# A change to a kernel

A Trainium2 kernel in Tile for eight cores. Each change is traced through the code before it is run; then its result is given, and at the end why.

## The inputs

From the reference program:

~~~python
D_MODEL = 1024
BATCH = 1
SEQ = 1024
DEPTH = 1
SSD_HEADS = 16
SSD_HEAD_DIM = 64
SSD_INNER = SSD_HEADS * SSD_HEAD_DIM
SSD_GROUPS = 2
SSD_STATE = 128
SSD_BC = SSD_GROUPS * SSD_STATE
SSD_CONV = 4
SSD_CONV_DIM = SSD_INNER + 2 * SSD_BC
SSD_CHUNK = 128
DT_MIN = 0.001
DT_MAX = 0.1
ATT_HEADS = 16
ATT_KV_HEADS = 4
ATT_HEAD_DIM = 64
ATT_INNER = ATT_HEADS * ATT_HEAD_DIM
IDX_HEADS = 8
IDX_DIM = 64
TOPK_MAX = 256
Q_BLOCK = 128
MIX_WIDTH = SSD_INNER + ATT_INNER
IN_SPLITS = (SSD_INNER, SSD_CONV_DIM, SSD_HEADS,
             ATT_INNER, ATT_KV_HEADS * ATT_HEAD_DIM, ATT_KV_HEADS * ATT_HEAD_DIM,
             IDX_HEADS * IDX_DIM, IDX_DIM, IDX_HEADS)
D_IN_PROJ = sum(IN_SPLITS)
D_FF = 2816
FFN_CONV = 3
LN_EPS = 1e-5
RMS_EPS = 1e-5
DEEPNORM_ALPHA = (2 * DEPTH) ** 0.25
DEEPNORM_BETA = (8 * DEPTH) ** -0.25
kernel_name = "hymba_ssd_dsa_convffn_deepnorm"
_first_inputs = setup_float32
_narrow_inputs = setup_float32
~~~

## The kernel

This version passes the check below. Parts that the changes do not touch are left out, as marked.

~~~python
import concourse.bass as bass
from concourse import mybir
from concourse.masks import make_identity
BF = mybir.dt.bfloat16
F32 = mybir.dt.float32
I8 = mybir.dt.int8
I16 = mybir.dt.int16
I32 = mybir.dt.int32
ALU = mybir.AluOpType
ACTF = mybir.ActivationFunctionType
AX = mybir.AxisListType
RG = [list(range(8))]
ALPHA = 2.0 ** 0.25
NEG = -1.0e30
INVIS = -1.875
INVIS_KEY = -0x3FF0
SC_SCALE = 2.0 ** -60
TOPK = 256
MASK8 = -128.0
DMA_DEPTH = 3
def input_shard_spec():
    return {"x": (None, ("core_a", "core_b", "hbm"), None)}
def kernel(tc, ins, outs):
    nc = tc.nc
    V, S, G, PE, SP = nc.vector, nc.scalar, nc.gpsimd, nc.tensor, nc.sync
# ... lines 26 to 33 left out
    with es:
        const = es.enter_context(tc.sbuf_pool(name="const", bufs=1))
# ... lines 36 to 40 left out
        def ps1(shape, dt=F32, tag="ps1"):
            return psA.tile(shape, dt, name=tag, tag=tag)
        def ps2(shape, dt=F32):
            return psB.tile(shape, dt, name="ps2", tag="ps2")
        def wslot(name="wslot"):
            return wpool.tile([128, 8192], BF, name=name, tag="wslot", bufs=8)
        def f4(name):
            return work.tile([128, 1024], F32, name=name, tag="f4", bufs=3)
        def b2(name, dt=BF):
            return work.tile([128, 1024], dt, name=name, tag="b2", bufs=5)
        class Carve:
            def __init__(self, t):
                self.t, self.o = t, 0
            def take(self, n):
                v = self.t[:, self.o:self.o + n]
                self.o += n
                assert self.o <= 8192
                return v
        ident = const.tile([128, 128], BF, name="ident")
# ... lines 60 to 62 left out
        def sync_after(i, trig):
            tc.add_manual_dep(
                i.ins, trig.ins.name,
                mybir.DependencyInfo(mybir.DependencyClass.Sync, mybir.DependencyReason.DATA),
                reason="bandwidth",
            )
        def order(i, prev):
            tc.add_manual_dep(
                i.ins, prev.ins.name,
                mybir.DependencyInfo(mybir.DependencyClass.NoSync, mybir.DependencyReason.DATA),
                reason="order",
            )
        wq_hist = []
        def wload(dst, src):
            i = SP.dma_start(out=dst, in_=src)
            if wq_hist:
                order(i, wq_hist[-1])
            if len(wq_hist) >= DMA_DEPTH:
                sync_after(i, wq_hist[-DMA_DEPTH])
            wq_hist.append(i)
            return i
        def kview(c0, n):
            return w_in[:, c0:c0 + n].rearrange("(k p) c -> p k c", p=128)
        wA = wslot("wA")[:].rearrange("p (k c) -> p k c", c=1024)
        xTall = wslot("xTall")[:].rearrange("p (r f) -> p r f", f=1024)
# ... lines 88 to 91 left out
        xr = const.tile([128, 1024], BF, name="xr")
# ... lines 93 to 95 left out
        SP.dma_start(out=wA[:, :, 512:1024], in_=kview(4112, 512))
        wload(wBC[:, 0:4, :], kview(2048, 512)[:, 0:4, :])
        pid = SP.partition_id()
        pr1 = const.tile([60, 128], BF, name="pr1")
        pr4 = const.tile([24, 128], BF, name="pr4")
        pr2 = const.tile([88, 128], BF, name="pr2")
        pr3 = const.tile([88, 128], BF, name="pr3")
        hb = const.tile([128, 4, 64], BF, name="hb")
        S.dma_start(out=hb[:, 1, :], in_=ins["idx_k_norm_g"][0].partition_broadcast(128))
        S.dma_start(out=hb[:, 2, :], in_=ins["idx_k_norm_b"][0].partition_broadcast(128))
        nhalf = const.tile([128, 1], F32, name="nhalf")
        V.memset(nhalf[:], -0.5)
        warm = work.tile([128, 1], F32, name="warm")
        def preload(func, prevs):
            i = S.activation(warm[:], nhalf[:], func)
            for p in prevs:
                order(i, p)
            return i
        i_pre = preload(ACTF.Exp, [])
        order(S.dma_start(out=pr1[0:48, :], in_=ins["ssd_conv_w"][0].rearrange("j (t p) -> (j t) p", p=128)), i_pre)
        S.dma_start(out=pr1[48:60, :], in_=ins["ssd_conv_b"][0].rearrange("(t p) -> t p", p=128))
        S.dma_start(out=hb[:, 0, 0:16], in_=ins["dt_bias"][0].partition_broadcast(128))
        S.dma_start(out=hb[:, 0, 16:32], in_=ins["a_log"][0].partition_broadcast(128))
        S.dma_start(out=hb[:, 0, 32:48], in_=ins["d_skip"][0].partition_broadcast(128))
        ones1 = const.tile([1, 128], F32, name="ones1")
        V.memset(ones1[:], 1.0)
        onesm = const.tile([128, 128], BF, name="onesm")
        V.memset(onesm[:], 1.0)
        onesf = const.tile([128, 128], F32, name="onesf")
        V.memset(onesf[:], 1.0)
        pidi = const.tile([1, 1], I32, name="pidi")
        vpid = V.partition_id()
        V.store(pidi[:], vpid)
        pidf1 = const.tile([1, 1], F32, name="pidf1")
# ... lines 130 to 132 left out
        pidf = const.tile([128, 1], F32, name="pidf")
        V.tensor_copy(pidf[:], p_pid[:])
        first = const.tile([128, 1], F32, name="first")
        V.tensor_scalar(out=first[:], in0=pidf[:], scalar1=0.5, scalar2=None, op0=ALU.is_ge)
        t128 = const.tile([128, 1], F32, name="t128")
        V.tensor_scalar(out=t128[:], in0=pidf[:], scalar1=128.0, scalar2=None, op0=ALU.mult)
        def rstd(dst, var_ap, scale, eps):
            tmp = work.tile([128, dst.shape[1]], F32, name="rstmp", tag="rstmp%d" % dst.shape[1])
            V.tensor_scalar(out=tmp[:], in0=var_ap, scalar1=scale, scalar2=eps, op0=ALU.mult, op1=ALU.add)
            G.tensor_tensor(out=dst, in0=tmp[:], in1=nhalf[:].to_broadcast([128, dst.shape[1]]), op=ALU.pow)
        def tcols(src, n, name, chained=False):
            p = ps1([128, n], BF)
            i_t = PE.transpose(p[:], src[0:n, :], ident[0:n, 0:n])
            if chained:
                chain(i_t)
            t = const.tile([128, n], F32, name=name)
            S.copy(t[:], p[:])
            return t
        xT = work.tile([128, 1040], BF, name="xT", tag="xt")[:, 0:1024]
        def keep_warm0(n, prev=None):
            p = ps1([128, 512], tag="px")
            for _ in range(n):
                i = PE.matmul(p[:], ident[:], ident[:].unsqueeze(1).to_broadcast([128, 4, 128]), start=True, stop=True)
                if prev is not None:
                    order(i, prev)
            return i
# ... lines 159 to 162 left out
        V.tensor_copy(xT[:, 512:1024], p_x[:, 4:8, :].rearrange("p a b -> p (a b)"))
        def xk(k):
            return xT[:, k * 128:(k + 1) * 128]
        ssd1 = Carve(wslot("ssd1"))
# ... lines 167 to 169 left out
        LT = LTf.rearrange("p (c l) -> p c l", l=128)
# ... lines 171 to 184 left out
        def allgather(dst, src):
            with tc.collective(replica_groups=RG, shared_outs=[dst], sems=1) as cc:
                (recv,) = cc.sems
                inc = cc.remote_dma_broadcast_einops(dst, src, remote_sem=recv, repeat="R p f -> S p R f")
                cc.wait_inc(recv, inc, acquire=[dst])
                return cc.last_trigger
        def alltoall(dst, src):
            with tc.collective(replica_groups=RG, shared_outs=[dst], sems=1) as cc:
                (recv,) = cc.sems
                inc = cc.remote_dma_broadcast_einops(dst, src, remote_sem=recv, rearrange="R p S f -> S p R f")
                trig = cc.last_trigger
                cc.wait_inc(recv, inc, acquire=[dst])
                return trig
        def exchange(pairs):
            with tc.collective(replica_groups=RG, shared_outs=[d for d, _ in pairs], sems=len(pairs)) as cc:
                incs = [cc.remote_dma_broadcast_einops(d, a, remote_sem=sm, rearrange="R p S f -> S p R f") for (d, a), sm in zip(pairs, cc.sems)]
                for (d, _), n, sm in zip(pairs, incs, cc.sems):
                    cc.wait_inc(sm, n, acquire=[d])
        p_ki = ps1([128, 72])
        for k in range(8):
            i_kim = PE.matmul(p_ki[:], xk(k), wKW[:, k, :], start=(k == 0), stop=(k == 7))
        wi = const.tile([128, 8], F32, name="wi")
        V.tensor_copy(wi[:], p_ki[:, 64:72])
        st = work.tile([128, 6], F32, name="st")
        mv = work.tile([128, 2], F32, name="mv")
        V.bn_stats(st[:], p_ki[:, 0:64])
        V.bn_aggr(mv[:], st[:])
        dsend = const.tile([128, 8, 4], BF, name="dsend")
        drecv = const.tile([128, 8, 4], BF, name="drecv")
# ... lines 214 to 217 left out
        rki = work.tile([128, 1], F32, name="rki")
        rstd(rki[:], mv[:, 1:2], 1.0, 1e-5)
        V.tensor_copy(dsend[:, :, 0:2], p_dt[:])
        V.tensor_tensor(out=dsend[:, :, 2:4], in0=p_dt[:], in1=dsend[:, :, 0:2], op=ALU.subtract)
        kin = work.tile([128, 64], F32, name="kin")
        V.tensor_scalar(out=kin[:], in0=p_ki[:, 0:64], scalar1=mv[:, 0:1], scalar2=rki[:], op0=ALU.subtract, op1=ALU.mult)
        V.tensor_tensor(out=kin[:], in0=kin[:], in1=hb[:, 1, :], op=ALU.mult)
        ki2 = work.tile([128, 2, 64], BF, name="ki2")
        V.tensor_tensor(out=ki2[:], in0=kin[:].unsqueeze(1).to_broadcast([128, 2, 64]),
                        in1=hb[:, 2, :].unsqueeze(1).to_broadcast([128, 2, 64]), op=ALU.add)
        p_kt = ps1([128, 128], BF)
        i_kt = PE.transpose(p_kt[:], ki2[:].rearrange("p a b -> p (a b)"), ident[:])
        ki_send = const.tile([128, 128], BF, name="ki_send")
        i_ki = V.tensor_copy(ki_send[:], p_kt[:])
        kiT = const.tile([128, 8, 128], BF, name="kiT", tag="t2a")
        early = work.tile([128, 4096], BF, name="early", tag="c8")
# ... lines 234 to 238 left out
        pcx = const.tile([128, 5], F32, name="pcx")
        G.tensor_copy(pcx[:].unsqueeze(2), pc1[:].rearrange("p (j t) -> p j t", t=12)[:, :, bass.ds(gp, 1)])
        with tc.collective(replica_groups=RG, shared_outs=[xTall, kiT[:], drecv[:]], sems=3) as cc:
            sem_x, sem_k, sem_d = cc.sems
            inc_k = cc.remote_dma_broadcast_einops(kiT[:], ki_send[:], remote_sem=sem_k, repeat="R p f -> S p R f")
            inc_d = cc.remote_dma_broadcast_einops(drecv[:], dsend[:], remote_sem=sem_d, rearrange="R p S f -> S p R f")
            inc_x = cc.remote_dma_broadcast_einops(xTall, xT, remote_sem=sem_x, repeat="R p f -> S p R f")
            trig_x = cc.last_trigger
            cc.wait_inc(sem_k, inc_k, acquire=[kiT[:]])
            cc.wait_inc(sem_d, inc_d, acquire=[drecv[:]])
            for i in list(range(4, 20)) + list(range(4)):
                j, t = i % 4, i // 4
                wcol = pc1[:, j * 12 + 7 + t:j * 12 + 8 + t] if t else pcx[:, j:j + 1]
                i_pool = G.tensor_scalar(out=dcv[:, i, :], in0=ident[:], scalar1=wcol, scalar2=1.0, op0=ALU.mult, op1=ALU.mult)
                order(i_pool, trig_x)
            wait_x = cc.wait_inc(sem_x, inc_x, acquire=[xTall])
            order(wait_x, i_pool)
        order(G.tensor_scalar(out=xTh[:, :, 0:3], in0=xTall[:, bass.ds(gprev, 1), :].rearrange("p o (k f) -> p (o k) f", f=128)[:, :, 125:128],
                              scalar1=first[:], scalar2=1.0, op0=ALU.mult, op1=ALU.mult), wait_x)
        dtx = work.tile([128, 8, 2], F32, name="dtx")
        order(G.tensor_tensor(out=dtx[:], in0=drecv[:, :, 0:2], in1=drecv[:, :, 2:4], op=ALU.add), wait_x)
        G.tensor_tensor(out=dtx[:], in0=dtx[:], in1=hb[:, 0, bass.ds(gp * 2, 2)].unsqueeze(1).to_broadcast([128, 8, 2]), op=ALU.add)
        dtx = dtx[:].rearrange("p c a -> p (c a)")
        dta = work.tile([128, 16], F32, name="dta")
        dtm = work.tile([128, 16], F32, name="dtm")
        alog = work.tile([128, 2], F32, name="alog")
        G.tensor_scalar(out=dta[:], in0=dtx, scalar1=0.0, scalar2=-2.0, op0=ALU.max, op1=ALU.mult)
        G.tensor_tensor(out=dta[:], in0=dta[:], in1=dtx, op=ALU.add)
        order(G.tensor_copy(alog[:], hb[:, 0, bass.ds(gp * 2 + 16, 2)]), wait_x)
        i_pool = G.tensor_scalar(out=dtm[:], in0=dtx, scalar1=0.0, scalar2=1.0, op0=ALU.max, op1=ALU.mult)
        def wslice(c0):
            t = wsm.take(1024).rearrange("p (k c) -> p k c", c=128)
            return t, wload(t, w_in[:, bass.ds(c0, 128)].rearrange("(k p) c -> p k c", p=128))
        V.memset(qiz, 0.0)
        p_qi = ps1([128, 4, 128], tag="px")
        for ct in range(4):
            for k in range(8):
                i_m = PE.matmul(p_qi[:, ct, :], wA[:, k, 512 + ct * 128:640 + ct * 128], xk(k), start=(k == 0), stop=(k == 7))
                if ct == 0 and k == 0:
                    order(i_m, i_kt)
        i_qz = S.copy(qiz[0:64, :, 0, :], p_qi[0:64])
        V.tensor_copy(qiz[64:128, :, 1, :], p_qi[64:128])
        sync_after(wload(wBC[:, 4:8, :], kview(2048, 512)[:, 4:8, :]), i_qz)
        wXS, _ = wslice(1024 + pid * 128)
        wload(wA[:, :, 0:512], kview(3600, 512))
        wQ, _ = wslice(2576 + pid * 128)
        wZ, _ = wslice(pid * 128)
        dg = b2("dg")
        for h in range(8):
            order(V.tensor_scalar(out=dg[:, h * 128:(h + 1) * 128], in0=ident[:], scalar1=wi[:, h:h + 1], scalar2=SC_SCALE, op0=ALU.mult, op1=ALU.mult), i_ki)
        order(V.tensor_scalar(out=cmask, in0=iot[:], scalar1=t128[:], scalar2=INVIS, op0=ALU.is_gt, op1=ALU.mult), i_ki)
        tri = const.tile([128, 128], F32, name="tri")
        i_tri = V.tensor_scalar(out=tri[:], in0=iot[:, 0:128], scalar1=0.0, scalar2=None, op0=ALU.is_ge)
        order(i_tri, i_ki)
        mneg = const.tile([128, 128], BF, name="mneg")
        order(V.tensor_scalar(out=mneg[:], in0=iot[:, 0:128], scalar1=0.0, scalar2=NEG, op0=ALU.is_lt, op1=ALU.mult), i_ki)
        sel = const.tile([48, 16], BF, name="sel")
        order(V.tensor_tensor(out=sel[:], in0=ident[0:48, 0:16], in1=ident[0:48, 16:32], op=ALU.add), i_ki)
        V.tensor_tensor(out=sel[:], in0=sel[:], in1=ident[0:48, 32:48], op=ALU.add)
        dD = const.tile([128, 2, 64], BF, name="dD")
        i_dD = V.tensor_tensor(out=dD[:], in0=ident[:].rearrange("p (a d) -> p a d", a=2),
                        in1=hb[:, 0, bass.ds(vpid * 2 + 32, 2)].unsqueeze(2).to_broadcast([128, 2, 64]), op=ALU.mult)
        dd_op = i_dD
        order(V.memset(pre[:, 0:3], 0.0), i_ki)
        bsend = xdt.rearrange("p (g s f) -> p g s f", g=2, f=128)
        csend = xw.rearrange("p (g s f) -> p g s f", g=2, f=128)
        ksend = Cpf[0:64, 0:1024].rearrange("p (s f) -> p s f", f=128)
        vsend = Cpf[:, 1024:1536].rearrange("p (s f) -> p s f", f=64)
        p_sc = ps2([128, 1024])
        kiTf = kiT[:].rearrange("p r f -> p (r f)")
        pe_last = i_m
        rl = {}
        def chain(i):
            nonlocal pe_last
            order(i, pe_last)
            pe_last = i
        i_ra = i_rv = None
        class Chained:
            def matmul(self, *a, **k):
                i = PE.matmul(*a, **k)
                chain(i)
                return i
            def transpose(self, *a, **k):
                i = PE.transpose(*a, **k)
                chain(i)
                return i
        PC = Chained()
        def idx_qk(h, hf):
            nonlocal i_ra, i_rv
            p_s = ps1([128, 512], tag="ps1" if h % 2 else "px")
            chain(PE.matmul(p_s[:], qiz[:, h // 2, h % 2, :], kiTf[:, hf * 512:(hf + 1) * 512], start=True, stop=True))
            rl[h, hf] = two.tile([128, 1024], BF, name="relu", tag="pT" if hf else "pr")
            if hf == 0:
                i_ra = S.activation(rl[h, hf][:, 0:512], p_s[:], ACTF.Relu)
            else:
                i_rv = V.tensor_scalar(out=rl[h, hf][:, 0:512], in0=p_s[:], scalar1=0.0, scalar2=None, op0=ALU.max)
# ... lines 335 to 345 left out
        V.tensor_tensor(out=scb[:], in0=p_sc[:], in1=cmask, op=ALU.add)
# ... lines 347 to 349 left out
        V.tensor_scalar(out=u[:], in0=raw, scalar1=-1.0, scalar2=-32768.0, op0=ALU.mult, op1=ALU.add)
        order(dd_op, V.tensor_tensor(out=key[:], in0=raw, in1=u[:], op=ALU.max))
        ta = work.tile([128, 1], F32, name="ta")
        cnt = work.tile([128, 1], F32, name="cnt")
        inc = work.tile([128, 1], F32, name="inc")
        junk = b2("junk")
        V.memset(ta[:], 0.0)
        with tc.high_priority():
# ... lines 358 to 361 left out
            need = work.tile([128, 1], F32, name="need")
            nv = work.tile([128, 1], F32, name="nv")
# ... lines 364 to 373 left out
            mb = const.tile([128, 1024], I8, name="mb")
            i_mb = V.tensor_scalar(out=mb[:], in0=k2[:], scalar1=ta[:], scalar2=MASK8, op0=ALU.is_le, op1=ALU.mult)
        xbcT = work.tile([128, 3, 1024], BF, name="xbcT", tag="t6")
# ... lines 377 to 383 left out
        ea_log = work.tile([128, 2], F32, name="ea_log")
# ... lines 385 to 388 left out
        dt = work.tile([128, 16], F32, name="dt")
        G.tensor_tensor(out=dt[:], in0=dtm[:], in1=dta[:], op=ALU.add)
        dtA = work.tile([128, 16], F32, name="dtA")
        G.tensor_tensor(out=dtA[:].rearrange("p (c a) -> p c a", a=2), in0=dt[:].rearrange("p (c a) -> p c a", a=2),
                        in1=ea_log[:].unsqueeze(1).to_broadcast([128, 8, 2]), op=ALU.mult)
        lnd = work.tile([128, 16], F32, name="lnd")
        G.tensor_scalar(out=lnd[:], in0=dt[:], scalar1=1e-30, scalar2=1.0, op0=ALU.max, op1=ALU.mult)
        i_ln = S.activation(lnd[:], lnd[:], ACTF.Ln)
        i_pre = preload(ACTF.Silu, [i_ln])
        def project(w, hf):
            p = ps1([128, 512])
            for k in range(8):
                PC.matmul(p[:], w[:, k, :], xTall[:, hf * 4:(hf + 1) * 4, k * 128:(k + 1) * 128], start=(k == 0), stop=(k == 7))
            return p
        def proj_xs(hf):
            p = project(wXS, hf)
            S.copy(pre[:, 3 + hf * 512:3 + (hf + 1) * 512], p[:])
        p_a = ps2([128, 2, 16])
        PC.matmul(p_a[:, 0, :], tri[:], dtA[:], start=True, stop=True)
        PC.matmul(p_a[:, 1, :], onesf[:], dtA[:], start=True, stop=True)
        acs = work.tile([128, 16], F32, name="acs")
        nacs = work.tile([128, 16], F32, name="nacs")
        V.tensor_copy(nacs[:], p_a[:, 0, :])
        dte = work.tile([128, 16], F32, name="dte")
        V.tensor_tensor(out=dte[:], in0=nacs[:], in1=p_a[:, 1, :], op=ALU.subtract)
        G.tensor_scalar(out=acs[:], in0=nacs[:], scalar1=-1.0, scalar2=1.0, op0=ALU.mult, op1=ALU.mult)
        acs3 = work.tile([128, 48], BF, name="acs3")
        rem = work.tile([128, 16], F32, name="rem")
        G.tensor_copy(acs3[:, 0:16], acs[:])
        G.tensor_tensor(out=rem[:], in0=acs[:], in1=acs3[:, 0:16], op=ALU.subtract)
        G.tensor_copy(acs3[:, 16:32], rem[:])
        G.tensor_tensor(out=acs3[:, 32:48], in0=rem[:], in1=acs3[:, 16:32], op=ALU.subtract)
        nacs2 = work.tile([128, 16], F32, name="nacs2")
        G.tensor_tensor(out=nacs2[:], in0=nacs[:], in1=lnd[:], op=ALU.add)
        proj_xs(0)
        for bi, dst in enumerate((bsend, csend)):
            p_cv = ps1([128, 2, 128], tag="px" if bi else "ps1")
            for g in range(2):
                t = bi * 2 + g
                for j in range(4):
                    PC.matmul(p_cv[:, g, :], dcv[:, 4 + t * 4 + j, :], bco[:, t, j:j + 128], start=(j == 0), stop=(j == 3))
            for g in range(2):
                t = bi * 2 + g
                i_bcs = S.activation(dst[:, g], p_cv[:, g, :].unsqueeze(1).to_broadcast([128, 4, 128]), ACTF.Silu, bias=pc1[:, 56 + t:57 + t])
                order(i_bcs, i_pre)
        acsT = work.tile([48, 128], BF, name="acsT")
        p_at = ps1([48, 128], BF, tag="px")
        PC.transpose(p_at[:], acs3[:], ident[:])
        V.tensor_copy(acsT[:], p_at[:])
        proj_xs(1)
        p_c0 = ps2([128, 1024])
        for hf in range(2):
            for j in range(4):
                PC.matmul(p_c0[:, hf * 512:(hf + 1) * 512], dcv[:, j, :], pre[:, j + hf * 512:j + hf * 512 + 512], start=(j == 0), stop=(j == 3))
        i_sx = S.activation(xbcT[:, 0, :], p_c0[:], ACTF.Silu, bias=pcx[:, 4:5])
        order(i_sx, i_bcs)
        p_k = ps1([128, 2, 128])
        for t in range(2):
            for k in range(8):
                PC.matmul(p_k[:, t, :], wA[:, k, t * 128:(t + 1) * 128], xk(k), start=(k == 0), stop=(k == 7))
        for t in range(2):
            for hh in range(2):
                S.copy(ksend[:, t * 4 + hh * 2:t * 4 + hh * 2 + 2, :], p_k[hh * 64:(hh + 1) * 64, t, :].unsqueeze(1).to_broadcast([64, 2, 128]))
        p_v = ps1([128, 4, 64], tag="px")
        for k in range(8):
            PC.matmul(p_v[:].rearrange("p a b -> p (a b)"), xk(k), wA[:, k, 256:512], start=(k == 0), stop=(k == 7))
        S.copy(vsend.rearrange("p (n s) f -> p n s f", s=2), p_v[:].unsqueeze(2).to_broadcast([128, 4, 2, 64]))
        kT = const.tile([128, 2, 1024], BF, name="kT")
        order(G.memset(kT[64:128, 0, :], 0.0), i_pool)
        order(G.memset(kT[0:64, 1, :], 0.0), i_pool)
        Vt = const.tile([128, 8, 66], BF, name="Vt")
        V.memset(Vt[:, :, 64:65], 1.0)
        exchange([(xbcT[:, 1, :].rearrange("p (r f) -> p r f", f=128), bsend.rearrange("p g s f -> p (g s) f")), (xbcT[:, 2, :].rearrange("p (r f) -> p r f", f=128), csend.rearrange("p g s f -> p (g s) f")), (kT[0:64, 0, :].rearrange("p (r f) -> p r f", f=128), ksend), (Vt[:, :, 0:64], vsend)])
        order(V.tensor_copy(kT[64:128, 1, :], kT[0:64, 0, :]), i_mb)
        order(S.activation(dte[:], dte[:], ACTF.Exp), i_sx)
        dtw = work.tile([128, 16], F32, name="dtw")
        G.tensor_tensor(out=dtw[:], in0=dte[:], in1=dt[:], op=ALU.mult)
        dec = work.tile([128, 16], F32, name="dec")
        order(S.activation(dec[:], p_a[:, 1, :], ACTF.Exp, scale=-1.0), i_sx)
        G.memset(dec[:, 0:2], 0.0)
        dec8 = f4("dec8")
        G.tensor_copy(dec8[:].rearrange("p (a d c) -> p a d c", a=2, c=8),
                      dec[:].rearrange("p (c a) -> p a c", a=2).unsqueeze(2).to_broadcast([128, 2, 64, 8]))
        qT = const.tile([128, 1024], BF, name="qT")
        def proj_q(hf):
            p = project(wQ, hf)
            S.activation(qT[:, hf * 512:(hf + 1) * 512], p[:], ACTF.Copy, scale=2.0 ** -64)
        exps = []
        def exps_c(a):
            for c4 in range(2):
                p_e = ps1([128, 4, 128], tag="px")
                for cc in range(4):
                    ca = (c4 * 4 + cc) * 2 + a
                    PC.matmul(p_e[:, cc, :], sel[:, ca:ca + 1].to_broadcast([48, 128]), acsT[:], start=True, stop=True)
                exps.append(S.activation(Ex[:, a, c4 * 512:(c4 + 1) * 512], p_e[:].rearrange("p a b -> p (a b)"), ACTF.Exp))
        def exps_l(q4):
            p_l = ps1([128, 4, 128], tag="px")
            PC.matmul(p_l[:], ident[:], mneg[:].unsqueeze(1).to_broadcast([128, 4, 128]), start=True, stop=False, skip_group_check=True)
            for hh in range(4):
                PC.matmul(p_l[:, hh, :], sel[:, q4 * 4 + hh:q4 * 4 + hh + 1].to_broadcast([48, 128]), acsT[:], start=False, stop=True, skip_group_check=True)
            for hh in range(4):
                h = q4 * 4 + hh
                exps.append(S.activation(LT[:, h, :], p_l[:, hh, :], ACTF.Exp, bias=nacs2[:, h:h + 1]))
        def rows(dst, t):
            p_t = ps1([128, 8, 128], BF, tag="px")
            for c in range(8):
                PC.transpose(p_t[:, c, :], xbcT[:, t, c * 128:(c + 1) * 128], ident[:])
            S.copy(dst, p_t[:].rearrange("p a b -> p (a b)"))
        def cb_rows(c4):
            p_cb = ps1([128, 4, 128], tag="px")
            for cc in range(4):
                sl = slice((c4 * 4 + cc) * 128, (c4 * 4 + cc + 1) * 128)
                PC.matmul(p_cb[:, cc, :], xbcT[:, 1, sl], xbcT[:, 2, sl], start=True, stop=True)
            S.copy(cbT[:, c4 * 4:(c4 + 1) * 4, :], p_cb[:])
        LT4 = LT.rearrange("p (c a) l -> p c a l", a=2)
        exps_c(0)
        rows(xrow, 0)
        exps_c(1)
        exps_l(0)
        exps_l(1)
        proj_q(0)
        exps_l(2)
        exps_l(3)
        proj_q(1)
        cb_rows(0)
        cb_rows(1)
        rows(brow, 1)
        G.tensor_tensor(out=xw.rearrange("p (h d) -> p h d", d=64), in0=xrow.rearrange("p (h d) -> p h d", d=64),
                        in1=dtw[:].unsqueeze(2).to_broadcast([128, 16, 64]), op=ALU.mult)
        for a in range(2):
            G.tensor_tensor(out=Cp[:, a, :], in0=Ex[:, a, :], in1=xbcT[:, 2, :], op=ALU.mult)
        for a in range(2):
            order(V.tensor_tensor(out=LT4[:, :, a, :], in0=LT4[:, :, a, :], in1=cbT, op=ALU.mult), i_mb)
        for a in range(2):
            p_st = ps1([128, 64, 8], tag="px")
            for c in range(8):
                PC.matmul(p_st[:, :, c], brow[:, c * 128:(c + 1) * 128], xw[:, c * 128 + a * 64:c * 128 + (a + 1) * 64], start=True, stop=True)
            i_m = V.tensor_tensor_scan(out=incl[:, a].rearrange("p d c -> p (d c)"), data0=dec8[:, a * 512:(a + 1) * 512],
                                       data1=p_st[:].rearrange("p d c -> p (d c)"), initial=0.0, op0=ALU.mult, op1=ALU.add)
            order(i_m, i_mb)
        zs = const.tile([128, 1024], BF, name="zs", tag="t2b")
        p_z = ps2([128, 1024])
        for hf in range(2):
            for k in range(8):
                PC.matmul(p_z[:, hf * 512:(hf + 1) * 512], wZ[:, k, :], xTall[:, hf * 4:(hf + 1) * 4, k * 128:(k + 1) * 128], start=(k == 0), stop=(k == 7))
        tz = f4("tz")
        order(S.activation(tz[:], p_z[:], ACTF.Tanh, scale=0.5), exps[-1])
        order(V.scalar_tensor_tensor(out=zs[:], in0=tz[:], scalar=1.0, in1=p_z[:], op0=ALU.add, op1=ALU.mult), i_mb)
        mall = work.tile([128, 8, 1024], I8, name="mall", tag="c8")
        trig_m = allgather(mall[:], mb[:])
        fcw = ins["ffn_conv_w"][0].rearrange("j (t p) -> (j t) p", p=128)
        SP.dma_start(out=pr4[0:8, :], in_=ins["ln1_g"][0].rearrange("(t p) -> t p", p=128))
        SP.dma_start(out=pr4[8:16, :], in_=ins["ln1_b"][0].rearrange("(t p) -> t p", p=128))
        SP.dma_start(out=pr4[16:24, :], in_=ins["ssd_norm_g"][0].rearrange("(t p) -> t p", p=128))
        SP.dma_start(out=pr2[:], in_=fcw[0:88, :])
        SP.dma_start(out=pr3[0:44, :], in_=fcw[88:132, :])
        SP.dma_start(out=pr3[44:88, :], in_=ins["ffn_conv_b"][0].rearrange("(t p) -> t p", p=128))
        wO = []
        for c in range(2):
            t = wslot()[:].rearrange("p (k c) -> p k c", c=1024)
            for k in range(0, 8, 2):
                wload(t[:, k:k + 2, :], w_out[(c * 8 + k) * 128:(c * 8 + k + 2) * 128, :].rearrange("(k p) c -> p k c", p=128))
            wO.append(t)
        wU, wD = [], []
        def load_up(c):
            nt = 4 if c < 5 else 2
            t = wslot()[:].rearrange("p (k f) -> p k f", f=1024)
            tv = t[:, :, 0:2 * nt * 128].rearrange("p k (b f) -> p k b f", b=2)
            src = w_up.rearrange("(k p) (b f) -> k p b f", p=128, b=2)
            for k in range(8):
                wload(tv[:, k], src[k, :, :, c * 512:c * 512 + nt * 128])
            wU.append(tv)
        def load_dn(c):
            n = 8 if c < 2 else 6
            t = wslot()[:].rearrange("p (k f) -> p k f", f=1024)
            for k in range(0, n, 2):
                wload(t[:, k:k + 2, :], w_dn[(c * 8 + k) * 128:(c * 8 + k + 2) * 128, :].rearrange("(k p) c -> p k c", p=128))
            wD.append(t)
        load_up(0)
        sync_after(wq_hist[-4], trig_m)
        load_up(1)
        load_up(2)
        load_dn(0)
        load_up(3)
        load_up(4)
        pc4 = tcols(pr4, 24, "pc4", True)
        pc2 = tcols(pr2, 88, "pc2", True)
        pc3 = tcols(pr3, 88, "pc3", True)
        rsum = work.tile([128, 16], F32, name="rsum")
        nmax = work.tile([128, 16], F32, name="nmax")
        yaT = work.tile([128, 8, 128], BF, name="yaT", tag="ys")
        items = [(j, a) for j in (2, 7, 3, 6, 4, 5, 1, 0) for a in range(2)]
        a_s, a_t, a_y = {}, {}, {}
        def att_scores(i):
            j, a = items[i]
            n = 128 * (j + 1)
            p_s = ps2([128, 1024])
            for h0 in range(0, n, 512):
                h1 = min(n, h0 + 512)
                PC.matmul(p_s[:, h0:h1], qT[:, j * 128:(j + 1) * 128], kT[:, a, h0:h1], start=True, stop=True)
            c = slice(j * 2 + a, j * 2 + a + 1)
            sm = f4("sm")
            V.tensor_tensor_reduce(out=sm[:, 0:n], in0=p_s[:, 0:n], in1=mall[:, j, 0:n], scale=-(2.0 ** 61), scalar=3.0e38,
                                   op0=ALU.add, op1=ALU.min, accum_out=nmax[:, c])
            pr = two.tile([128, 1024], BF, name="pr", tag="pr")
            S.activation(pr[:, 0:n], sm[:, 0:n], ACTF.Exp, bias=nmax[:, c], scale=-1.0)
            a_s[i] = pr
        def att_transpose(i):
            j, a = items[i]
            pr = a_s.pop(i)
            p_pt = ps1([128, 8, 128], BF, tag="px")
            for t in range(j + 1):
                PC.transpose(p_pt[:, t, :], pr[:, t * 128:(t + 1) * 128], ident[:])
            pT = two.tile([128, 8, 128], BF, name="pT", tag="pT")
            if a == 0:
                V.tensor_copy(pT[:, 0:j + 1, :], p_pt[:, 0:j + 1, :])
            else:
                S.copy(pT[:, 0:j + 1, :], p_pt[:, 0:j + 1, :])
            a_t[i] = pT
        def att_values(i):
            j, a = items[i]
            pT = a_t.pop(i)
            if a == 0:
                a_y[j] = ps1([128, 512])
            p_y = a_y[j][:, 0:132].rearrange("p (a d) -> p a d", a=2)
            for t in range(j + 1):
                PC.matmul(p_y[:, a, 0:65], pT[:, t, :], Vt[:, t, 0:65], start=(t == 0), stop=(t == j))
            if a == 1:
                V.reciprocal(rsum[:, j * 2:j * 2 + 2], p_y[:, :, 64])
                ya = two.tile([128, 2, 64], BF, name="ya", tag="ya")
                V.tensor_tensor(out=ya[:], in0=p_y[:, :, 0:64], in1=rsum[:, j * 2:j * 2 + 2].unsqueeze(2).to_broadcast([128, 2, 64]), op=ALU.mult)
                a_y[j] = (a_y[j], ya)
        def att_out(i):
            j, a = items[i]
            if a == 0:
                return None
            pb, ya = a_y.pop(j)
            p_yt = pb[:, 256:320].bitcast(BF)
            PC.transpose(p_yt, ya[:].rearrange("p a d -> p (a d)"), ident[:])
            return S.copy(yaT[:, j, :], p_yt)
        n_it = len(items)
        att_scores(0)
        att_scores(1)
        ysend = work.tile([128, 1024], BF, name="ysend", tag="ys")
        for hf in range(2):
            p_y = ps1([128, 512])
            PC.matmul(p_y[:], dD[:].rearrange("p a d -> p (a d)"), xbcT[:, 0, hf * 512:(hf + 1) * 512], start=True, stop=False, skip_group_check=True)
            for cc in range(4):
                c = hf * 4 + cc
                sl = slice(cc * 128, (cc + 1) * 128)
                for a in range(2):
                    ps = slice(a * 64, (a + 1) * 64)
                    PC.matmul(p_y[ps, sl], xrow[:, c * 128 + a * 64:c * 128 + (a + 1) * 64], LT[:, c * 2 + a, :], start=False, stop=True, skip_group_check=True)
                    if c:
                        PC.matmul(p_y[ps, sl], incl[:, a, :, c - 1], Cp[:, a, c * 128:(c + 1) * 128], start=False, stop=True, skip_group_check=True)
            V.scalar_tensor_tensor(out=ysend[:, hf * 512:(hf + 1) * 512], in0=p_y[:], scalar=0.5, in1=zs[:, hf * 512:(hf + 1) * 512], op0=ALU.mult, op1=ALU.mult)
        yrS = const.tile([128, 8, 128], BF, name="yrS", tag="t2a")
        alltoall(yrS[:], ysend[:].rearrange("p (s f) -> p s f", s=8))
        sq = b2("sq")
        G.tensor_tensor(out=sq[:], in0=yrS[:].rearrange("p r f -> p (r f)"), in1=yrS[:].rearrange("p r f -> p (r f)"), op=ALU.mult)
        gT = b2("gT")
        G.tensor_tensor(out=gT[:].rearrange("p (r f) -> p r f", r=8), in0=yrS[:], in1=pc4[:, 16:24].unsqueeze(2).to_broadcast([128, 8, 128]), op=ALU.mult)
        rgb = work.tile([128, 2, 128], F32, name="rgb")
        def ssd_norm():
            p_q = ps1([128, 258])
            for g in range(2):
                for t in range(4):
                    PC.matmul(p_q[:, 256 + g:257 + g], sq[:, (g * 4 + t) * 128:(g * 4 + t + 1) * 128], onesm[:, 0:1], start=(t == 0), stop=(t == 3))
            rg = work.tile([128, 2], F32, name="rg")
            rg2 = work.tile([128, 4], BF, name="rg2")
            rstd(rg[:], p_q[:, 256:258], 1.0 / 512, 1e-5)
            G.tensor_copy(rg2[:, 0:2], rg[:])
            G.tensor_tensor(out=rg2[:, 2:4], in0=rg[:], in1=rg2[:, 0:2], op=ALU.subtract)
            return p_q, rg2
        def ssd_scale(p_q, rg2):
            for g in range(2):
                for h in range(2):
                    PC.matmul(p_q[:, g * 128:(g + 1) * 128], rg2[:, h * 2 + g:h * 2 + g + 1].to_broadcast([128, 128]), ident[:], start=(h == 0), stop=(h == 1))
            S.copy(rgb[:], p_q[:, 0:256].rearrange("p (g f) -> p g f", g=2))
            G.tensor_tensor(out=gT[:].rearrange("p (g r f) -> p g r f", g=2, f=128), in0=gT[:].rearrange("p (g r f) -> p g r f", g=2, f=128),
                            in1=rgb[:].unsqueeze(2).to_broadcast([128, 2, 4, 128]), op=ALU.mult)
        for i in range(n_it + 3):
            if i + 2 < n_it:
                att_scores(i + 2)
            if i < n_it:
                att_transpose(i)
            if i >= 2 and 0 <= i - 2 < n_it:
                i_ya = att_out(i - 2)
            if 0 <= i - 1 < n_it:
                att_values(i - 1)
            if i == 6:
                p_qr = ssd_norm()
            if i == 7:
                ssd_scale(*p_qr)
        preload(ACTF.Silu, [i_ya])
        def keep_warm(n):
            p = ps1([128, 512])
            for _ in range(n):
                PC.matmul(p[:], ident[:], wO[1][:, 0, 0:512], start=True, stop=True)
        p_m = [ps2([128, 512]) for _ in range(2)]
        for hf in range(2):
            for t in range(8):
                PC.matmul(p_m[hf][:], gT[:, t * 128:(t + 1) * 128], wO[0][:, t, hf * 512:(hf + 1) * 512], start=(t == 0), stop=False, skip_group_check=True)
        yrA = const.tile([128, 8, 128], BF, name="yrA", tag="t2b")
        trig_a = alltoall(yrA[:], yaT[:])
        load_dn(1)
        sync_after(wq_hist[-4], trig_a)
        load_up(5)
        load_dn(2)
        lnb = work.tile([128, 4, 1024], BF, name="lnb", tag="c8")
        for i, nm in enumerate(("ln1_g", "ln1_b", "ln2_g", "ln2_b")):
            wload(lnb[:, i, :], ins[nm][0].partition_broadcast(128))
        r1 = work.tile([128, 1024], F32, name="r1", tag="r1")
        st2 = work.tile([128, 2, 6], F32, name="st2")
        mv2 = work.tile([128, 2], F32, name="mv2")
        for hf in range(2):
            sl = slice(hf * 512, (hf + 1) * 512)
            for t in range(8):
                PC.matmul(p_m[hf][:], yrA[:, t, :], wO[1][:, t, sl], start=False, stop=(t == 7), skip_group_check=True)
            V.scalar_tensor_tensor(out=r1[:, sl], in0=xr[:, sl], scalar=ALPHA, in1=p_m[hf][:], op0=ALU.mult, op1=ALU.add)
            V.bn_stats(st2[:, hf, :], r1[:, sl])
        V.bn_aggr(mv2[:], st2[:].rearrange("p a b -> p (a b)"))
        rs1 = work.tile([128, 1], F32, name="rs1")
        rstd(rs1[:], mv2[:, 1:2], 1.0, 1e-5)
        zn = b2("zn")
        for hf in range(2):
# ... lines 715 to 717 left out
        hT = work.tile([128, 8, 130], BF, name="hT", tag="xt")
        for hf in range(2):
            p_ht = ps1([128, 4, 128], BF, tag="px" if hf else "ps1")
            for tt in range(4):
                t = hf * 4 + tt
                PC.transpose(p_ht[:, tt, :], zn[:, t * 128:(t + 1) * 128], ident[:])
            for tt in range(4):
                t = hf * 4 + tt
                if hf:
                    V.tensor_scalar(out=hT[:, t, 2:130], in0=p_ht[:, tt, :], scalar1=pc4[:, t:t + 1], scalar2=pc4[:, 8 + t:9 + t], op0=ALU.mult, op1=ALU.add)
                else:
                    i_hT = S.activation(hT[:, t, 2:130], p_ht[:, tt, :], ACTF.Identity, scale=pc4[:, t:t + 1], bias=pc4[:, 8 + t:9 + t])
        hsend = work.tile([128, 16], BF, name="hsend")
        V.tensor_copy(hsend[:].rearrange("p (a b) -> p a b", b=2), hT[:, :, 128:130])
        hall = work.tile([128, 8, 16], BF, name="hall")
        allgather(hall[:], hsend[:])
        prevcore = (vpid + 7) % 8
        V.tensor_scalar(out=hT[:, :, 0:2], in0=hall[:, bass.ds(prevcore, 1), :].rearrange("p o (a b) -> p (o a) b", b=2),
                        scalar1=first[:], scalar2=None, op0=ALU.mult)
        hrow = f4("hrow")
        G.tensor_tensor(out=hrow[:], in0=zn[:], in1=lnb[:, 0, :], op=ALU.mult)
        G.tensor_tensor(out=hrow[:], in0=hrow[:], in1=lnb[:, 1, :], op=ALU.add)
        r2 = r1
        aT = work.tile([128, 22, 128], BF, name="aT", tag="t6")
        p_f = [ps2([128, 512]) for _ in range(2)]
        def cw(j, t):
            i = j * 44 + t
            return pc2[:, i:i + 1] if i < 88 else pc3[:, i - 88:i - 87]
        def down(i, hf):
            PE.matmul(p_f[hf][:], aT[:, i, :], wD[i // 8][:, i % 8, hf * 512:(hf + 1) * 512], start=(i == 0), stop=(i == 21))
        p_us = {}
        def conv_gate(i):
            p_u = p_us[i]
            ub = two.tile([128, 2, 128], F32, name="ub", tag="ub")
            for bb in range(2):
                t = bb * 22 + i
                S.activation(ub[:, bb, :], p_u[:, bb, 2:130], ACTF.Identity, scale=cw(2, t), bias=pc3[:, 44 + t:45 + t])
                V.scalar_tensor_tensor(out=ub[:, bb, :], in0=p_u[:, bb, 1:129], scalar=cw(1, t), in1=ub[:, bb, :], op0=ALU.mult, op1=ALU.add)
                V.scalar_tensor_tensor(out=ub[:, bb, :], in0=p_u[:, bb, 0:128], scalar=cw(0, t), in1=ub[:, bb, :], op0=ALU.mult, op1=ALU.add)
            sg = two.tile([128, 128], F32, name="sg", tag="sg")
            S.activation(sg[:], ub[:, 0, :], ACTF.Silu)
            G.tensor_tensor(out=aT[:, i, :], in0=sg[:], in1=ub[:, 1, :], op=ALU.mult)
# ... lines 760 to 780 left out
        for hf in range(2):
            for i in range(18, 22):
                down(i, hf)
        st3 = work.tile([128, 2, 6], F32, name="st3")
        mv3 = work.tile([128, 2], F32, name="mv3")
        for hf in range(2):
# ... lines 787 to 790 left out
        rs2 = work.tile([128, 1], F32, name="rs2")
        rstd(rs2[:], mv3[:, 1:2], 1.0, 1e-5)
        zo = b2("zo")
        for hf in range(2):
            sl = slice(hf * 512, (hf + 1) * 512)
            V.scalar_tensor_tensor(out=r2[:, sl], in0=r2[:, sl], scalar=mv3[:, 0:1], in1=lnb[:, 2, sl], op0=ALU.subtract, op1=ALU.mult)
        for hf in range(2):
# ... lines 798 to 801 left out
        SP.dma_start(out=out[0].rearrange("(r p) f -> p r f", r=8), in_=every)
~~~

## The check

Each version is built for the chip and then run in the instruction-level simulator with its race detector on. The run must end, and the outputs must be finite and agree with the reference within bounds. A version can fail by a data race, a semaphore race, a deadlock, NaN or inf, wrong values, a read of memory that it has not written, or a refusal by the build. The simulator fills memory that was never written with NaN and refuses most reads of bytes that still belong to an earlier tile. Tile gives a tile its slot at its first write; tiles of one tag take their slots in the order in which the code first writes them, while other ready work may be reordered; a deadlock over slots is found when the kernel is built. The race detector takes semaphore waits and drains, with what follows from them, as order. Queue order serves between TensorE's matmuls and transposes, except in the row-tile case below; on another engine it does not order a compute instruction's write after an earlier compute instruction's read, whatever the distance. It also counts as data races, when nothing orders them, two engines on one PSUM bank and 32-partition quadrant, reads included; two matmuls from different row tiles of one tiling mode into one bank and quadrant; and two Pool instructions in which different Q7 cores both read or both write the same 16 partitions, the cores being counted from each operand's start partition. A wait on an engine's compute instruction covers its earlier compute instructions. Most reads of SBUF or PSUM bytes last written under another tensor's name are refused, padding included.

## Change 1, to the kernel above

~~~diff
--- before.py
+++ after.py
@@ -283,6 +283,13 @@
         wload(wA[:, :, 0:512], kview(3600, 512))
         wQ, _ = wslice(2576 + pid * 128)
         wZ, _ = wslice(pid * 128)
+        fcw = ins["ffn_conv_w"][0].rearrange("j (t p) -> (j t) p", p=128)
+        SP.dma_start(out=pr4[0:8, :], in_=ins["ln1_g"][0].rearrange("(t p) -> t p", p=128))
+        SP.dma_start(out=pr4[8:16, :], in_=ins["ln1_b"][0].rearrange("(t p) -> t p", p=128))
+        SP.dma_start(out=pr4[16:24, :], in_=ins["ssd_norm_g"][0].rearrange("(t p) -> t p", p=128))
+        SP.dma_start(out=pr2[:], in_=fcw[0:88, :])
+        SP.dma_start(out=pr3[0:44, :], in_=fcw[88:132, :])
+        SP.dma_start(out=pr3[44:88, :], in_=ins["ffn_conv_b"][0].rearrange("(t p) -> t p", p=128))
         dg = b2("dg")
         for h in range(8):
             order(V.tensor_scalar(out=dg[:, h * 128:(h + 1) * 128], in0=ident[:], scalar1=wi[:, h:h + 1], scalar2=SC_SCALE, op0=ALU.mult, op1=ALU.mult), i_ki)
@@ -442,24 +449,6 @@
                 PC.matmul(p_c0[:, hf * 512:(hf + 1) * 512], dcv[:, j, :], pre[:, j + hf * 512:j + hf * 512 + 512], start=(j == 0), stop=(j == 3))
         i_sx = S.activation(xbcT[:, 0, :], p_c0[:], ACTF.Silu, bias=pcx[:, 4:5])
         order(i_sx, i_bcs)
-        p_k = ps1([128, 2, 128])
-        for t in range(2):
-            for k in range(8):
-                PC.matmul(p_k[:, t, :], wA[:, k, t * 128:(t + 1) * 128], xk(k), start=(k == 0), stop=(k == 7))
-        for t in range(2):
-            for hh in range(2):
-                S.copy(ksend[:, t * 4 + hh * 2:t * 4 + hh * 2 + 2, :], p_k[hh * 64:(hh + 1) * 64, t, :].unsqueeze(1).to_broadcast([64, 2, 128]))
-        p_v = ps1([128, 4, 64], tag="px")
-        for k in range(8):
-            PC.matmul(p_v[:].rearrange("p a b -> p (a b)"), xk(k), wA[:, k, 256:512], start=(k == 0), stop=(k == 7))
-        S.copy(vsend.rearrange("p (n s) f -> p n s f", s=2), p_v[:].unsqueeze(2).to_broadcast([128, 4, 2, 64]))
-        kT = const.tile([128, 2, 1024], BF, name="kT")
-        order(G.memset(kT[64:128, 0, :], 0.0), i_pool)
-        order(G.memset(kT[0:64, 1, :], 0.0), i_pool)
-        Vt = const.tile([128, 8, 66], BF, name="Vt")
-        V.memset(Vt[:, :, 64:65], 1.0)
-        exchange([(xbcT[:, 1, :].rearrange("p (r f) -> p r f", f=128), bsend.rearrange("p g s f -> p (g s) f")), (xbcT[:, 2, :].rearrange("p (r f) -> p r f", f=128), csend.rearrange("p g s f -> p (g s) f")), (kT[0:64, 0, :].rearrange("p (r f) -> p r f", f=128), ksend), (Vt[:, :, 0:64], vsend)])
-        order(V.tensor_copy(kT[64:128, 1, :], kT[0:64, 0, :]), i_mb)
         order(S.activation(dte[:], dte[:], ACTF.Exp), i_sx)
         dtw = work.tile([128, 16], F32, name="dtw")
         G.tensor_tensor(out=dtw[:], in0=dte[:], in1=dt[:], op=ALU.mult)
@@ -502,17 +491,48 @@
             S.copy(cbT[:, c4 * 4:(c4 + 1) * 4, :], p_cb[:])
         LT4 = LT.rearrange("p (c a) l -> p c a l", a=2)
         exps_c(0)
+        zs = const.tile([128, 1024], BF, name="zs", tag="t2b")
+        p_z = ps2([128, 1024])
+        def proj_z(hf):
+            for k in range(8):
+                PC.matmul(p_z[:, hf * 512:(hf + 1) * 512], wZ[:, k, :], xTall[:, hf * 4:(hf + 1) * 4, k * 128:(k + 1) * 128], start=(k == 0), stop=(k == 7))
+        proj_z(0)
         rows(xrow, 0)
         exps_c(1)
+        proj_z(1)
         exps_l(0)
         exps_l(1)
+        p_k = ps1([128, 2, 128])
+        for t in range(2):
+            for k in range(8):
+                PC.matmul(p_k[:, t, :], wA[:, k, t * 128:(t + 1) * 128], xk(k), start=(k == 0), stop=(k == 7))
+        for t in range(2):
+            for hh in range(2):
+                S.copy(ksend[:, t * 4 + hh * 2:t * 4 + hh * 2 + 2, :], p_k[hh * 64:(hh + 1) * 64, t, :].unsqueeze(1).to_broadcast([64, 2, 128]))
+        p_v = ps1([128, 4, 64], tag="px")
+        for k in range(8):
+            PC.matmul(p_v[:].rearrange("p a b -> p (a b)"), xk(k), wA[:, k, 256:512], start=(k == 0), stop=(k == 7))
+        S.copy(vsend.rearrange("p (n s) f -> p n s f", s=2), p_v[:].unsqueeze(2).to_broadcast([128, 4, 2, 64]))
+        kT = const.tile([128, 2, 1024], BF, name="kT")
+        order(G.memset(kT[64:128, 0, :], 0.0), i_pool)
+        order(G.memset(kT[0:64, 1, :], 0.0), i_pool)
+        Vt = const.tile([128, 8, 66], BF, name="Vt")
+        V.memset(Vt[:, :, 64:65], 1.0)
+        exchange([(xbcT[:, 1, :].rearrange("p (r f) -> p r f", f=128), bsend.rearrange("p g s f -> p (g s) f")), (xbcT[:, 2, :].rearrange("p (r f) -> p r f", f=128), csend.rearrange("p g s f -> p (g s) f")), (kT[0:64, 0, :].rearrange("p (r f) -> p r f", f=128), ksend), (Vt[:, :, 0:64], vsend)])
+        order(V.tensor_copy(kT[64:128, 1, :], kT[0:64, 0, :]), i_mb)
         proj_q(0)
         exps_l(2)
         exps_l(3)
         proj_q(1)
+        tz = f4("tz")
+        S.activation(tz[:], p_z[:], ACTF.Tanh, scale=0.5)
+        order(V.scalar_tensor_tensor(out=zs[:], in0=tz[:], scalar=1.0, in1=p_z[:], op0=ALU.add, op1=ALU.mult), i_mb)
         cb_rows(0)
         cb_rows(1)
         rows(brow, 1)
+        pc4 = tcols(pr4, 24, "pc4", True)
+        pc2 = tcols(pr2, 88, "pc2", True)
+        pc3 = tcols(pr3, 88, "pc3", True)
         G.tensor_tensor(out=xw.rearrange("p (h d) -> p h d", d=64), in0=xrow.rearrange("p (h d) -> p h d", d=64),
                         in1=dtw[:].unsqueeze(2).to_broadcast([128, 16, 64]), op=ALU.mult)
         for a in range(2):
@@ -526,23 +546,8 @@
             i_m = V.tensor_tensor_scan(out=incl[:, a].rearrange("p d c -> p (d c)"), data0=dec8[:, a * 512:(a + 1) * 512],
                                        data1=p_st[:].rearrange("p d c -> p (d c)"), initial=0.0, op0=ALU.mult, op1=ALU.add)
             order(i_m, i_mb)
-        zs = const.tile([128, 1024], BF, name="zs", tag="t2b")
-        p_z = ps2([128, 1024])
-        for hf in range(2):
-            for k in range(8):
-                PC.matmul(p_z[:, hf * 512:(hf + 1) * 512], wZ[:, k, :], xTall[:, hf * 4:(hf + 1) * 4, k * 128:(k + 1) * 128], start=(k == 0), stop=(k == 7))
-        tz = f4("tz")
-        order(S.activation(tz[:], p_z[:], ACTF.Tanh, scale=0.5), exps[-1])
-        order(V.scalar_tensor_tensor(out=zs[:], in0=tz[:], scalar=1.0, in1=p_z[:], op0=ALU.add, op1=ALU.mult), i_mb)
         mall = work.tile([128, 8, 1024], I8, name="mall", tag="c8")
         trig_m = allgather(mall[:], mb[:])
-        fcw = ins["ffn_conv_w"][0].rearrange("j (t p) -> (j t) p", p=128)
-        SP.dma_start(out=pr4[0:8, :], in_=ins["ln1_g"][0].rearrange("(t p) -> t p", p=128))
-        SP.dma_start(out=pr4[8:16, :], in_=ins["ln1_b"][0].rearrange("(t p) -> t p", p=128))
-        SP.dma_start(out=pr4[16:24, :], in_=ins["ssd_norm_g"][0].rearrange("(t p) -> t p", p=128))
-        SP.dma_start(out=pr2[:], in_=fcw[0:88, :])
-        SP.dma_start(out=pr3[0:44, :], in_=fcw[88:132, :])
-        SP.dma_start(out=pr3[44:88, :], in_=ins["ffn_conv_b"][0].rearrange("(t p) -> t p", p=128))
         wO = []
         for c in range(2):
             t = wslot()[:].rearrange("p (k c) -> p k c", c=1024)
@@ -571,14 +576,11 @@
         load_dn(0)
         load_up(3)
         load_up(4)
-        pc4 = tcols(pr4, 24, "pc4", True)
-        pc2 = tcols(pr2, 88, "pc2", True)
-        pc3 = tcols(pr3, 88, "pc3", True)
         rsum = work.tile([128, 16], F32, name="rsum")
         nmax = work.tile([128, 16], F32, name="nmax")
         yaT = work.tile([128, 8, 128], BF, name="yaT", tag="ys")
         items = [(j, a) for j in (2, 7, 3, 6, 4, 5, 1, 0) for a in range(2)]
-        a_s, a_t, a_y = {}, {}, {}
+        a_m, a_s, a_t, a_y, a_p = {}, {}, {}, {}, {}
         def att_scores(i):
             j, a = items[i]
             n = 128 * (j + 1)
@@ -588,7 +590,7 @@
                 PC.matmul(p_s[:, h0:h1], qT[:, j * 128:(j + 1) * 128], kT[:, a, h0:h1], start=True, stop=True)
             c = slice(j * 2 + a, j * 2 + a + 1)
             sm = f4("sm")
-            V.tensor_tensor_reduce(out=sm[:, 0:n], in0=p_s[:, 0:n], in1=mall[:, j, 0:n], scale=-(2.0 ** 61), scalar=3.0e38,
+            a_m[i] = V.tensor_tensor_reduce(out=sm[:, 0:n], in0=p_s[:, 0:n], in1=mall[:, j, 0:n], scale=-(2.0 ** 61), scalar=3.0e38,
                                    op0=ALU.add, op1=ALU.min, accum_out=nmax[:, c])
             pr = two.tile([128, 1024], BF, name="pr", tag="pr")
             S.activation(pr[:, 0:n], sm[:, 0:n], ACTF.Exp, bias=nmax[:, c], scale=-1.0)
@@ -608,22 +610,22 @@
         def att_values(i):
             j, a = items[i]
             pT = a_t.pop(i)
-            if a == 0:
-                a_y[j] = ps1([128, 512])
-            p_y = a_y[j][:, 0:132].rearrange("p (a d) -> p a d", a=2)
+            o = (i // 2) % 2 * 196
+            if i % 4 == 0:
+                a_p[0] = ps1([128, 512])
+            p_y = a_p[0][:, o:o + 132].rearrange("p (a d) -> p a d", a=2)
             for t in range(j + 1):
                 PC.matmul(p_y[:, a, 0:65], pT[:, t, :], Vt[:, t, 0:65], start=(t == 0), stop=(t == j))
             if a == 1:
                 V.reciprocal(rsum[:, j * 2:j * 2 + 2], p_y[:, :, 64])
                 ya = two.tile([128, 2, 64], BF, name="ya", tag="ya")
                 V.tensor_tensor(out=ya[:], in0=p_y[:, :, 0:64], in1=rsum[:, j * 2:j * 2 + 2].unsqueeze(2).to_broadcast([128, 2, 64]), op=ALU.mult)
-                a_y[j] = (a_y[j], ya)
+                a_y[j] = (a_p[0][:, o + 132:o + 196].bitcast(BF), ya)
         def att_out(i):
             j, a = items[i]
             if a == 0:
                 return None
-            pb, ya = a_y.pop(j)
-            p_yt = pb[:, 256:320].bitcast(BF)
+            p_yt, ya = a_y.pop(j)
             PC.transpose(p_yt, ya[:].rearrange("p a d -> p (a d)"), ident[:])
             return S.copy(yaT[:, j, :], p_yt)
         n_it = len(items)
@@ -641,7 +643,8 @@
                     PC.matmul(p_y[ps, sl], xrow[:, c * 128 + a * 64:c * 128 + (a + 1) * 64], LT[:, c * 2 + a, :], start=False, stop=True, skip_group_check=True)
                     if c:
                         PC.matmul(p_y[ps, sl], incl[:, a, :, c - 1], Cp[:, a, c * 128:(c + 1) * 128], start=False, stop=True, skip_group_check=True)
-            V.scalar_tensor_tensor(out=ysend[:, hf * 512:(hf + 1) * 512], in0=p_y[:], scalar=0.5, in1=zs[:, hf * 512:(hf + 1) * 512], op0=ALU.mult, op1=ALU.mult)
+            i_ys = V.scalar_tensor_tensor(out=ysend[:, hf * 512:(hf + 1) * 512], in0=p_y[:], scalar=0.5, in1=zs[:, hf * 512:(hf + 1) * 512], op0=ALU.mult, op1=ALU.mult)
+            order(i_ys, a_m[1])
         yrS = const.tile([128, 8, 128], BF, name="yrS", tag="t2a")
         alltoall(yrS[:], ysend[:].rearrange("p (s f) -> p s f", s=8))
         sq = b2("sq")
@@ -667,6 +670,15 @@
             S.copy(rgb[:], p_q[:, 0:256].rearrange("p (g f) -> p g f", g=2))
             G.tensor_tensor(out=gT[:].rearrange("p (g r f) -> p g r f", g=2, f=128), in0=gT[:].rearrange("p (g r f) -> p g r f", g=2, f=128),
                             in1=rgb[:].unsqueeze(2).to_broadcast([128, 2, 4, 128]), op=ALU.mult)
+        p_m = []
+        def ssd_out(n):
+            for _ in range(n):
+                hf, t = divmod(o_n[0], 8)
+                if t == 0:
+                    p_m.append(ps2([128, 512]))
+                PC.matmul(p_m[hf][:], gT[:, t * 128:(t + 1) * 128], wO[0][:, t, hf * 512:(hf + 1) * 512], start=(t == 0), stop=False, skip_group_check=True)
+                o_n[0] += 1
+        o_n = [0]
         for i in range(n_it + 3):
             if i + 2 < n_it:
                 att_scores(i + 2)
@@ -678,6 +690,8 @@
                 att_values(i - 1)
             if i == 6:
                 p_qr = ssd_norm()
+            if i in (16, 17):
+                ssd_out(2)
             if i == 7:
                 ssd_scale(*p_qr)
         preload(ACTF.Silu, [i_ya])
@@ -685,10 +699,7 @@
             p = ps1([128, 512])
             for _ in range(n):
                 PC.matmul(p[:], ident[:], wO[1][:, 0, 0:512], start=True, stop=True)
-        p_m = [ps2([128, 512]) for _ in range(2)]
-        for hf in range(2):
-            for t in range(8):
-                PC.matmul(p_m[hf][:], gT[:, t * 128:(t + 1) * 128], wO[0][:, t, hf * 512:(hf + 1) * 512], start=(t == 0), stop=False, skip_group_check=True)
+        ssd_out(16 - o_n[0])
         yrA = const.tile([128, 8, 128], BF, name="yrA", tag="t2b")
         trig_a = alltoall(yrA[:], yaT[:])
         load_dn(1)
~~~

### Trace

1. The diff, hunk by hunk.
 - Six `SP.dma_start` loads of `pr4`, `pr2`, `pr3` and the name `fcw` move up, behind `wZ`.
 - `p_k`, `p_v`, the `kT`/`Vt` fills and `exchange` move down, behind `exps_l(1)`.
 - `p_z` (tag ps2) is split into `proj_z(0)` and `proj_z(1)` among the exps; `tz` (f4) and `zs` (t2b) move up, and the order on `exps[-1]` goes.
 - The three `tcols` calls (tag ps1) move up before `p_st`.
 - `att_values` keeps two `j` in one ps1 bank, at offset 0 or 196; `att_out` takes its transposed view from there.
 - `a_m` holds the reduce instructions, and `i_ys` is ordered after `a_m[1]`.
 - `p_m` is built by `ssd_out`, partly in trips 16 and 17.

2. Small loads. Rows 0:8, 8:16 and 16:24 fill all 24 rows of `pr4`; `pr2` takes 88 rows; 0:44 and 44:88 fill `pr3`. The tiles are `const`, created above, and no other printed line writes them. `tcols(pr4, 24, ...)` reads rows 0:24 later in the code, so each read has a traced writer. `chain` is defined before the new place. The `pc4` columns 0:24 are then used by `gT` and `hT`, later still. These loads are not in `wq_hist`, so `wq_hist[-4]` at `trig_m` and `trig_a` still names the same loads. Closed.

3. Does anything read the exchanged data before the moved `exchange`? Between the old and new places stand the `dte`, `dec` and `dec8` work, the definitions, `exps_c(0)`, `proj_z(0)`, `rows(xrow, 0)`, `exps_c(1)`, `proj_z(1)`, `exps_l(0)` and `exps_l(1)`. `exps_c` reads `sel` and `acsT`; `exps_l` reads also `mneg` and `nacs2`; `rows(xrow, 0)` reads `xbcT[:, 0, ...]`, written by `i_sx`. `xbcT[:, 1]` and `[:, 2]` are first read in `cb_rows(0)`, `rows(brow, 1)` and `Cp`, all after the exchange. `kT` is first read by the V copy right behind the exchange, `Vt` in the attention. No read comes too soon.

4. Are the send buffers overwritten while waiting? `bsend` lies in `xdt`, `csend` in `xw`, `ksend` and `vsend` in `Cpf`. The printed writers of `xw` and `Cp` are the G multiplications after `rows(brow, 1)`, still behind the exchange, so Tile sees the sends' reads first. The exps write `Ex` and `LT`. Where these views are carved is partly left out; `Carve.take` gives disjoint ranges inside one slot. `wA[:, :, 0:512]` is read by `p_k` and `p_v` before any `wO` slot is written. Closed by code order.

5. Does the collective order differ between cores, or form a cycle? From the exchange to the attention's output, each core runs exchange, allgather of `mb`, alltoall of `ysend`, alltoall of `yaT`, in the same order as before. Inputs of the exchange are S copies or Silu activations of PE results; the PE chain before `p_k` needs `nacs2`, `acsT`, `xbcT[:, 0]` and `wZ`, none of which needs an exchanged byte. No cycle.

6. ps2 slots. The order of tiles is `p_sc`, `p_a`, `p_c0`, `p_z`, then scores. `p_z` is first written in `proj_z(0)`; the readers of `p_a` (`nacs`, `dte`, `dec`) and of `p_c0` (`i_sx`) all stand earlier and wait for nothing from `p_z`. Columns 0:512 and 512:1024 of `p_z` are separate banks, each started with k == 0. `tz` reads both after `proj_z(1)`, and `zs` reads after `i_mb`. `tz` comes after `dec8` in the f4 order, as before. The dropped order on `exps[-1]` carried no data; `tz` depends on `p_z` itself. Both halves are written, so nothing unwritten is read.

7. `zs` and tag t2b. The printed users are `zs` and `yrA`; `yrA` is written after the attention loop and `zs` is last read by `i_ys`. The distance to `yrA` only grows. An earlier user could sit in left-out lines, but it would precede `zs` in the code either way.

8. The shared attention bank, first trips. Items 0, 1: offset 0, tile made at item 0. Items 2, 3: offset 2//2%2*196 = 196. Item 4: new tile, offset 0. Item 15: 7%2*196 = 196. Values span o to o+132, the transposed block o+132 to o+196, which is 64 words or 128 bf16. The second block ends at 392, below 512, and starts at 196, so the two do not overlap. Byte offsets 528 and 1312 are element-aligned.

9. Can a `start=True` or a transpose spoil an open sum there? The Trainium skill's PSUM page states that such a matmul clears bits over the bank's written quadrants and keeps data, and that a narrow transpose clears them too. Trip 3: `att_out(1)` transposes into 132:196, then `att_values(2)` opens its group at 196. Trip 4 gives `att_values(3)`. All go through `PC`, which chains them, and each group runs to `stop` before the next instruction on that bank. Item 0's sum is complete when item 1 clears its bits. Finished data only needs to stay, and it does.

10. Does PE write the bank while V or S reads it? Item 1's reciprocal and product read columns 0:132 in trip 2; `att_out(1)` needs `ya`. Item 2's matmuls may come up while S copies `p_yt`. Both lie in one tile, and Tile serializes accesses of two engines to one bank within a tensor. That costs time, not order. The reads use columns 0:64 and 64 of each half, all written.

11. ps1 lifetimes. Tile for items 4 to 7 is made in trip 5, after `att_out(3)` in the same trip. `p_q` is made in trip 6 and last read in trip 7. The next tile comes in trip 9 after `att_out(7)`. At most two ps1 tiles overlap, as before, where `att_out(5)` overlapped `p_q`. The pool's buffer count is left out, but the need has not risen.

12. `ssd_out`. `o_n` is set before the first call. Trip 16 does t = 0, 1; trip 17 does t = 2, 3; the last call does 12. `divmod(8, 8)` = (1, 0) makes `p_m[1]`. Scores end with trip 13, so both ps2 slots become free by S and V work already issued. `gT` is scaled in trip 7. Each bank gets one start at t = 0; the `yrA` matmuls finish with `stop=(t == 7)`.

13. `order(i_ys, a_m[1])`: both on V. `a_m[1]` needs `p_s`, `mall` and an f4 slot; with three slots these are freed by the scans (`dec8`) and `zs` (`tz`), neither needing `ysend`. `mall` needs `mb` from all cores, produced before any `ysend`. Acyclic. `yaT` still follows `ysend` on tag ys by first write.

14. Pool neighbours: the two `kT` memsets move later but keep the order on `i_pool`; they write partitions 64:128 and 0:64 of separate planes, and `exchange` and the V copy depend on them through `kT`. Their exact slot in the queue is a scheduler matter that the lines do not fix.

15. Weighing: no fault follows from the lines. The riskiest new access is two `j` in one bank; chained groups that each finish, with `o = (i // 2) % 2 * 196` keeping columns apart, close it. The leftover risk is Pool scheduling and the unprinted slot counts. The forecast is a pass.

Verdict before the run: it passes the check (chance of passing: 83 in 100).

### Result

The version passed the check.

## Why change 1 passed

A near version produced NaN or inf:

~~~text
concourse.bass_interp.WorkerFailure: Worker process crashed during simulation: 1 (exit code 1), 2 (exit code 1), 3 (exit code 1), 4 (exit code 1), 5 (exit code 1), 6 (exit code 1), 7 (exit code 1), 8 (exit code 1)
Worker 1 raised bass_rust.NonfiniteError: ps1_804 has 3072 nan elements, 100%
(The other workers' errors are in this exception's `raised`, and on stderr.)
~~~

From that version to this one:

~~~diff
--- before.py
+++ after.py
@@ -284,4 +284,11 @@
         wQ, _ = wslice(2576 + pid * 128)
         wZ, _ = wslice(pid * 128)
+        fcw = ins["ffn_conv_w"][0].rearrange("j (t p) -> (j t) p", p=128)
+        SP.dma_start(out=pr4[0:8, :], in_=ins["ln1_g"][0].rearrange("(t p) -> t p", p=128))
+        SP.dma_start(out=pr4[8:16, :], in_=ins["ln1_b"][0].rearrange("(t p) -> t p", p=128))
+        SP.dma_start(out=pr4[16:24, :], in_=ins["ssd_norm_g"][0].rearrange("(t p) -> t p", p=128))
+        SP.dma_start(out=pr2[:], in_=fcw[0:88, :])
+        SP.dma_start(out=pr3[0:44, :], in_=fcw[88:132, :])
+        SP.dma_start(out=pr3[44:88, :], in_=ins["ffn_conv_b"][0].rearrange("(t p) -> t p", p=128))
         dg = b2("dg")
         for h in range(8):
@@ -542,11 +549,4 @@
         mall = work.tile([128, 8, 1024], I8, name="mall", tag="c8")
         trig_m = allgather(mall[:], mb[:])
-        fcw = ins["ffn_conv_w"][0].rearrange("j (t p) -> (j t) p", p=128)
-        SP.dma_start(out=pr4[0:8, :], in_=ins["ln1_g"][0].rearrange("(t p) -> t p", p=128))
-        SP.dma_start(out=pr4[8:16, :], in_=ins["ln1_b"][0].rearrange("(t p) -> t p", p=128))
-        SP.dma_start(out=pr4[16:24, :], in_=ins["ssd_norm_g"][0].rearrange("(t p) -> t p", p=128))
-        SP.dma_start(out=pr2[:], in_=fcw[0:88, :])
-        SP.dma_start(out=pr3[0:44, :], in_=fcw[88:132, :])
-        SP.dma_start(out=pr3[44:88, :], in_=ins["ffn_conv_b"][0].rearrange("(t p) -> t p", p=128))
         wO = []
         for c in range(2):
~~~

The weakest place is the pair of moves that must go together. `pc4 = tcols(pr4, 24, "pc4", True)` and its two fellows now stand after `rows(brow, 1)`, ahead of `trig_m = allgather(mall[:], mb[:])`, while the loads of `pr4`, `pr2` and `pr3` used to stand below that allgather. Tile tracks dependencies through the writes and reads in code order, so a transpose written above its load has no writer to wait for. The first hunk of the change puts the six `SP.dma_start` calls behind `wZ, _ = wslice(pid * 128)`, well above the `tcols` calls, so every row has a producer: 0:24 in `pr4`, 0:88 in `pr2`, 0:44 and 44:88 in `pr3`.

The near version differs in only that: the loads still sit below the allgather. Its message, "ps1_804 has 3072 nan elements, 100%", fits the first transpose: `p = ps1([128, n], BF)` with n = 24 holds 128 × 24 = 3072 elements. The message does not name `pr4`, but of the three moved transposes only that of `pr4` has 3072 elements; those of `pr2` and `pr3` have 128 × 88 = 11264. The deciding rule is the check's own: memory never written is NaN.

The shared attention bank also holds: blocks 0:196 and 196:392 are disjoint, and chained groups finish one after another.

On a chip. No chip run of this version is shown, and a pass in the simulator leaves that open.

The trace in hindsight. Step 2 decided it: it paired each moved `tcols` read with a load now above it, the very pairing the near version lacks. Steps 8 and 9 closed the other new risk, two `j` in one bank. Step 14 is false in one clause: the two memsets write `kT[64:128, 0, :]` and `kT[0:64, 1, :]`, while the exchange fills `kT[0:64, 0, :]` and the V copy reads that and writes `kT[64:128, 1, :]`, so neither shares a byte with the memsets or depends on them through `kT`; the printed readers of the memset bytes are the score matmuls. The verdict does not turn on it. Step 4 (carving of the send buffers), step 7 (earlier users of the tag) and step 11 (buffer count of the pool) rested on left-out lines. The pass settles for the simulator the doubts left by steps 11, 14 and 15: the slots suffice and the moved `kT` memsets race with nothing.

To carry over. When a change moves reads of a loaded tile earlier in a Tile kernel, check that the loads filling every row read move above them as well, since a read written above its load does not wait for it and can meet memory that nothing has written.
